# A change to a kernel

A Trainium2 kernel in raw Bass. Each change is traced through the code before it is run; then its result is given, and at the end why.

## The inputs

From the reference program:

~~~python
D_MODEL = 1024
BATCH = 1
SEQ = 512
DEPTH = 2
N_BRANCHES = 4
BRANCH_WIDTH = D_MODEL // 4
HEAD_DIM = 64
N_HEADS = BRANCH_WIDTH // HEAD_DIM
HGRN_CHUNK = 64
IDX_HEADS = 8
IDX_DIM = 32
TOPK_MAX = 256
Q_BLOCK = 128
ROPE_THETA = 10000.0
RWKV_W_LORA = 32
RWKV_A_LORA = 32
RWKV_V_LORA = 32
RWKV_G_LORA = 64
RWKV_COLS = 3 * BRANCH_WIDTH + RWKV_W_LORA + RWKV_A_LORA + RWKV_G_LORA
D_FF = 4 * D_MODEL
NORM_EPS = 1e-6
RWKV_GN_EPS = 64e-5
MASK_VALUE = -1e30
COL_SIZES = (
    BRANCH_WIDTH, BRANCH_WIDTH, BRANCH_WIDTH, BRANCH_WIDTH,
    BRANCH_WIDTH, BRANCH_WIDTH, BRANCH_WIDTH,
    IDX_HEADS * IDX_DIM, IDX_DIM, IDX_HEADS,
    RWKV_COLS,
    BRANCH_WIDTH, BRANCH_WIDTH, BRANCH_WIDTH, N_HEADS,
    N_BRANCHES * D_MODEL,
)
IN_COLS = sum(COL_SIZES)
kernel_name = 'hybrid_gated_hgrn2_dsa_rwkv7_fox'
F32 = jnp.float32
_drawn_inputs = setup_inputs
def setup_inputs(seed: int = 0) -> dict:
    key = jax.random.key(seed)
    ks = jax.random.split(key, 32)
    W = BRANCH_WIDTH
    def nrm(k, shape, scale):
        return scale * jax.random.normal(k, shape, F32)
    def gain(k, n):
        return 1.0 + nrm(k, (DEPTH, n), 0.02)
    return {
        'x': nrm(ks[0], (BATCH, SEQ, D_MODEL), 1.0),
        'norm_mix_pre': gain(ks[1], D_MODEL),
        'norm_mix_post': gain(ks[2], D_MODEL),
        'norm_mlp_pre': gain(ks[3], D_MODEL),
        'norm_mlp_post': gain(ks[4], D_MODEL),
        'w_in': nrm(ks[5], (DEPTH, D_MODEL, IN_COLS), D_MODEL ** -0.5),
        'w_branch': nrm(ks[6], (DEPTH, N_BRANCHES, W, D_MODEL), W ** -0.5),
        'w_out': nrm(ks[7], (DEPTH, D_MODEL, D_MODEL), D_MODEL ** -0.5),
        'hgrn_lb_logits': nrm(ks[8], (DEPTH, W), 1.0),
        'hgrn_norm_w': gain(ks[9], HEAD_DIM),
        'fox_f_bias': 2.0 + nrm(ks[10], (DEPTH, N_HEADS), 0.5),
        'rwkv_mu': jax.random.uniform(ks[11], (DEPTH, RWKV_COLS), F32),
        'rwkv_w0': -3.0 + nrm(ks[12], (DEPTH, W), 1.0),
        'rwkv_w2': nrm(ks[13], (DEPTH, RWKV_W_LORA, W), 0.5 * RWKV_W_LORA ** -0.5),
        'rwkv_a0': nrm(ks[14], (DEPTH, W), 0.5),
        'rwkv_a2': nrm(ks[15], (DEPTH, RWKV_A_LORA, W), RWKV_A_LORA ** -0.5),
        'rwkv_g2': nrm(ks[16], (DEPTH, RWKV_G_LORA, W), RWKV_G_LORA ** -0.5),
        'rwkv_k_k': 0.85 + nrm(ks[17], (DEPTH, W), 0.05),
        'rwkv_k_a': 1.0 + nrm(ks[18], (DEPTH, W), 0.05),
        'rwkv_r_k': nrm(ks[19], (DEPTH, N_HEADS, HEAD_DIM), 0.1),
        'rwkv_ln_w': gain(ks[20], W),
        'rwkv_ln_b': nrm(ks[21], (DEPTH, W), 0.02),
        'rwkv_v0': nrm(ks[22], (DEPTH - 1, W), 0.5),
        'rwkv_v1': nrm(ks[23], (DEPTH - 1, W, RWKV_V_LORA), W ** -0.5),
        'rwkv_v2': nrm(ks[24], (DEPTH - 1, RWKV_V_LORA, W), RWKV_V_LORA ** -0.5),
        'w_up': nrm(ks[25], (DEPTH, D_MODEL, D_FF), D_MODEL ** -0.5),
        'w_down': nrm(ks[26], (DEPTH, D_FF, D_MODEL), D_FF ** -0.5),
    }
def setup_inputs(seed=0):
    import zlib
    import numpy as np
    out = dict(_drawn_inputs(seed))
    spreads = {}
    factors = {'norm_mlp_pre': 2.72,
     'norm_mlp_post': 2.907,
     'hgrn_norm_w': 13.517,
     'rwkv_ln_w': 19.107,
     'rwkv_ln_b': 18.539,
     'norm_mix_post': 2.749,
     'fox_f_bias': 5.521,
     'rwkv_r_k': 4.058}
    for name, (base, spread) in spreads.items():
        noise = np.random.default_rng([zlib.crc32(name.encode()), seed]).standard_normal(out[name].shape)
        drawn = base * np.exp(spread * noise) if base else spread * noise
        out[name] = jnp.asarray(drawn.astype(out[name].dtype))
    for name, factor in factors.items():
        out[name] = (out[name] * factor).astype(out[name].dtype)
    return out
~~~

## The kernel

This version passes the check below. Parts that the changes do not touch are left out, as marked.

~~~python
import numpy as np
import concourse.bass as bass
from concourse import mybir
from contextlib import ExitStack
LAYERS, T, D = 2, 512, 1024
P = 128
KT = D // P
W = D // 4
HD = 64
H = W // HD
NT = T // P
FT = W // P
IH, IDIM, TOPK = 8, 32, min(256, T // 4)
DFF = 4 * D
QUARTERS = 4
EPS, GN_EPS = 1e-6, 64e-5
NEG = -8e30
TAKEN = -3e38
CH = KT * P
CHM = CH + FT * P
A_Q, A_F, A_I, A_G = 0, 256, 512, 768
B_Q, B_K, B_V, B_IQ, B_IK, B_IW = 1024, 1280, 1536, 1792, 2048, 2080
C_R, C_K, C_V, C_L = 2088, 2344, 2600, 2856
D_Q, D_K, D_V, D_F, GATE = 2984, 3240, 3496, 3752, 3756
SM_IK, SM_F, SM_IW = 0, 32, 64
PROJ_A = (("aq", "fm", 2), ("af", "fm", 2), ("ai", "tm", 2), ("ag", "fm", 2))
PROJ_B = (("bs", "fm", 1), ("bq", "fm", 2), ("bk", "fm", 2), ("biq", "fm", 2), ("bv", "tm", 2))
PROJ_C = (("cr", "fm", 2), ("ck", "fm", 2), ("cv", "fm", 2), ("cl", "fm", 1))
PROJ_D = (("dq", "fm", 2), ("dk", "fm", 2), ("dv", "tm", 2))
DENSE = []
# ... lines 31 to 39 left out
INDEX = {(n, i): k for k, (n, i, _, _) in enumerate(DENSE)}
TAKEN_BY = {e: [sum(x[3] == e for x in DENSE[:k + 1]) for k in range(MLP0)] for e in ("act", "dve")}
ACT0, DVE0 = TAKEN_BY["act"][-1], TAKEN_BY["dve"][-1]
CHUNK_OF = [sum(not x[0].startswith("branch") for x in DENSE[:k + 1]) - 1 for k in range(MLP0)]
LAST_OF_CHUNK = {c: k for k, c in enumerate(CHUNK_OF)}
MLP_CHUNK0 = CHUNK_OF[-1] + 1
CHUNKS = MLP_CHUNK0 + 16 * QUARTERS
NA, NB, NC, ND = (sum(n for _, _, n in x) for x in (PROJ_A, PROJ_B, PROJ_C, PROJ_D))
RUNS = (("proj", 0, 0, NA + NB + NC), ("merge", 0, NA + NB + NC, 2 * KT), ("proj", NA + NB + NC, NA + NB + NC + 2 * KT, ND),
# ... lines 49 to 56 left out
    at = 0
    def place(key, steps, limit):
        nonlocal at
        at = max(at, min(at + steps, END[INDEX[limit]]))
        reach[key], taken[key], gated[key] = at, at - TAKE_LAG, at - GATE_LAG
    def all_of(key, last):
        nonlocal at
        end = END[INDEX[last]]
        at = max(at, end)
        reach[key], taken[key], gated[key] = at, max(end, at - TAKE_LAG), max(end, at - GATE_LAG)
# ... lines 67 to 106 left out
TAKE_LAG, GATE_LAG = 4, 8
FILL = {"a_level": (8, 8, 8, 8, 8, 8, 8, 8), "a_keys": 2, "a_chunk": 2, "a_norm": 4, "b_rope": 2, "b_ix": 1, "b_topk": 5,
        "b_att": (1, 1), "c_start": 8, "c_prep": (4, 4, 4, 20), "c_mask": 3, "c_level": (1, 1), "c_out": (2, 2, 2), "c_norm": 4,
        "d_prep": 20, "d_att": (0, 0)}
REACH, TAKEN_TO, GATED_TO = schedule()
# ... lines 112 to 117 left out
NPAR = _n
PAR = NPAR + 256 + 64 + 256
# ... lines 120 to 124 left out
NCON = _n
LEVELS = [2 ** i for i in range(7)]
def constants():
# ... lines 128 to 133 left out
    def rot(dim):
        half, r = dim // 2, j % dim
        return np.where((r < half) & (i == j + half), -1.0, 0.0) + np.where((r >= half) & (i == j - half), 1.0, 0.0)
# ... lines 137 to 156 left out
    for k, dim in enumerate((HD, IDIM)):
        inv = (1.0 / (np.float32(10000.0) ** (np.arange(0, dim, 2, dtype=np.float32) / np.float32(dim)))).astype(np.float32)
        ang = np.arange(T, dtype=np.float32)[None, :] * inv[:, None]
        rope[:, 2 * k] = np.tile(np.cos(ang), (2 * P // dim, 1))
        rope[:, 2 * k + 1] = np.tile(np.sin(ang), (2 * P // dim, 1))
    return c, m.reshape(P, -1), rope.reshape(P, -1)
class Signal:
    def __init__(self, handle, name, per_layer):
        self.handle, self.name, self.per_layer, self.count = handle, name, per_layer, 0
    def at(self, layer, k):
        return self.handle, layer * self.per_layer + k
    def up(self, times=1):
        self.count += times
        return self.handle, 1
def trunk_kernel(nc, x_in, wproj, wmerge, wrest, par_in, con_in, mask_in, rope_in, out):
    f32, f32r, u8 = mybir.dt.float32, mybir.dt.float32r, mybir.dt.uint8
    ALU, ACT, AX = mybir.AluOpType, mybir.ActivationFunctionType, mybir.AxisListType
    nc.disable_value_cache = True
    MUL, ADD, SUB = ALU.mult, ALU.add, ALU.subtract
    ctx = ExitStack()
    with ctx:
        def sb(name, shape, dt=f32):
            return ctx.enter_context(nc.sbuf_tensor(name, shape, dt))
        signals = []
        def signal(name, per_layer):
            signals.append(Signal(ctx.enter_context(nc.semaphore(name)), name, per_layer))
            return signals[-1]
# ... lines 184 to 191 left out
        acc = slab[:, 16:20, :].rearrange("p a (t n) -> p (a t) n", n=T)
# ... lines 193 to 198 left out
        tmp = sb("tmp", [P, 4, T])
        rstd = sb("rstd", [P, T])
# ... lines 201 to 206 left out
        ps = [ctx.enter_context(nc.psum_tensor(f"bank{i}", [P, 512], f32)) for i in range(8)]
        def S(i, half=None):
            v = slab[:, i, :].rearrange("p (t n) -> p t n", t=FT)
            return v if half is None else v[:, half, :]
        def C(name, lo=0, hi=P, n=P):
            return con[lo:hi, CC[name]:CC[name] + n]
        def pcol(name, i=0, lo=0, hi=P):
            return par[lo:hi, PC[name] + i:PC[name] + i + 1]
        def heads(ap):
            return ap.rearrange("p (h t) -> p h t", h=H)
        def over_heads(ap):
            return ap[:, None, :].to_broadcast([P, H, P])
        def halves(ap, n, half):
            return ap.rearrange("p (b two n) -> p b two n", two=2, n=n)[:, :, half, :]
        def packed(ap, n):
            return ap.rearrange("p (b n) -> p b n", n=n)
        def level_half(side, k, n, half):
            m = (side * len(LEVELS) + k) * P
            v = halves(msk[:, m:m + P], n, half)
            return v[:, None, :, :].to_broadcast([P, H, P // (2 * n), n])
        def level(side, k):
            m = (side * len(LEVELS) + k) * P
            return over_heads(msk[:, m:m + P])
        def half(i):
            return slab[:, i // 2, (i % 2) * T:(i % 2 + 1) * T]
# ... lines 232 to 236 left out
        once = ctx.enter_context(nc.semaphore("tables_loaded"))
        x_loaded = ctx.enter_context(nc.semaphore("x_loaded"))
        masks_ready = ctx.enter_context(nc.semaphore("masks_ready"))
        cleared = ctx.enter_context(nc.semaphore("buffers_cleared"))
        carrier = ctx.enter_context(nc.semaphore("wait_carrier"))
        stored = ctx.enter_context(nc.semaphore("out_stored"))
        rope_in_ = signal("rope_loaded", 16)
        w_arrived = [ctx.enter_context(nc.semaphore(f"weights_arrived_{s}")) for s in range(2)]
        par_loaded = signal("params_loaded", 16)
        x_tiles = signal("x_updated", 2 * KT)
        X0 = KT + 1
        dense_done = signal("dense_done", MLP0 + 16 * QUARTERS)
        w_hi_done = signal("weights_hi_ready", CHUNKS)
        w_split = signal("weights_split", CHUNKS)
        act_took = signal("act_took_dense", ACT0 + 8 * QUARTERS)
        dve_took = signal("dve_took_dense", DVE0 + 8 * QUARTERS)
        dve_step = signal("dve_step", 245)
        act_step = signal("act_step", 8)
        squared = signal("squared", 4 * KT)
        sumsq = signal("sum_of_squares", 4 * KT)
        rstd_done = signal("rstd_by_exp", 4)
        h_raw = signal("h_ready", 2 * KT)
        h_hi = signal("h_hi_ready", 2 * KT)
        h_ready = signal("h_split", 2 * KT)
        a_prep = signal("a_gate_logit_ready", 1)
        a_ln = signal("a_log_gate_ready", 1)
        a_diff = signal("a_decay_exponents_ready", 8)
        a_exp = signal("a_decays_ready", 9)
        a_ops = signal("a_level_operands_ready", 9)
# ... lines 266 to 347 left out
        ONCE = 16 * 2
        @block.sync
        def _(sp):
            sp.dma_start(con[:, :], con_in).then_inc(once, 16)
            NM = 2 * len(LEVELS) * P
            sp.dma_start(slab[:, 0:2, :].rearrange("p a n -> p (a n)")[:, 0:NM], mask_in).then_inc(once, 16)
            sp.dma_start(x[:, :, :].rearrange("p k t -> p (k t)"), x_in).then_inc(x_loaded, 16)
            with sp.Fori(0, LAYERS) as layer:
                for name, at, first, count in RUNS:
                    src, size, per_layer = {"proj": (wproj, CH, NA + NB + NC + ND), "merge": (wmerge, CHM, 4 * KT),
                                            "rest": (wrest, CH, KT + 16 * QUARTERS)}[name]
                    with sp.Fori(0, count // 2) as pair:
                        for s in range(2):
                            row = sp.snap(layer * per_layer + 2 * pair + (at + s))
                            need = sp.snap(layer * CHUNKS + 2 * pair + (first + s + 1))
                            sp.wait_ge(w_split.handle, need)
                            sp.dma_start(wsl[:, s, 0:size],
                                         src[bass.ds(row, 1)].rearrange("a p n -> (a p) n")).then_inc(w_arrived[s], 16)
            sp.wait_ge(x_tiles.handle, LAYERS * 2 * KT + X0)
            sp.dma_start(out, x[:, :, :].rearrange("p k t -> p (k t)")).then_inc(stored, 16)
            sp.wait_ge(stored, 16)
        @block.tensor
        def _(pe):
# ... lines 371 to 373 left out
            with pe.Fori(0, LAYERS) as L:
                step = [0]
                def product3(o_, stat, mov, first, last):
                    mm(o_, stat[0], mov[0], start=first, stop=False)
                    mm(o_, stat[0], mov[1], start=False, stop=False)
                    return mm(o_, stat[1], mov[0], start=False, stop=last)
                def weights(c, off, k):
                    w0 = off + k * P
                    return [w[:, c % 2, w0:w0 + P] for w in wsp]
                def begin(d):
                    name, i, _, _ = DENSE[d]
                    n = int(name[-1]) if name.startswith("branch") else None
                    if n is None:
                        pe.wait_ge(*w_split.at(L, CHUNK_OF[d] + 3))
                    elif i == 0:
                        pe.wait_ge(*(y_ready.at(L, n // 2 + 1) if n % 2 == 0 else at_o.at(L, (n // 2 + 1) * NT)))
                    if d >= 4:
                        taker = DENSE[d - 4][3]
                        pe.wait_ge(*{"act": act_took, "dve": dve_took}[taker].at(L, TAKEN_BY[taker][d - 4]))
                def dense(place_):
                    for s_ in range(step[0], REACH[place_]):
                        d = sum(e <= s_ for e in END)
                        name, i, kind, _ = DENSE[d]
                        k = s_ - (END[d - 1] if d else 0)
                        if k == 0:
                            begin(d)
                        if d == 0:
                            pe.wait_ge(*h_ready.at(L, k + 1))
                        if name == "out" and i == 0:
                            pe.wait_ge(*m_split.at(L, k + 1))
                        o_ = ps[(BANK0 + d) % 4]
                        if kind == "tm":
                            tt, first_k = k // 2, k % 2 * (KT // 2)
                            for k_ in range(first_k, first_k + KT // 2):
                                ins = product3(o_[:, tt * P:(tt + 1) * P], [h[:, k_, tt * P:(tt + 1) * P] for h in hn],
                                               weights(CHUNK_OF[d], 0, k_), k_ == 0, k_ == KT - 1)
                        elif name.startswith("branch"):
                            ins = product3(o_[:, :], weights(CHUNK_OF[d], CH, k), [v[:, int(name[-1]) % 2, k, :] for v in y],
                                           k == 0, k == FT - 1)
                        else:
                            ins = product3(o_[:, :], weights(CHUNK_OF[d], 0, k),
                                           [v[:, k, :] for v in (u if name == "out" else hn)], k == 0, k == KT - 1)
                        if s_ + 1 == END[d]:
                            ins.then_inc(*dense_done.up())
                            if name == "out" and i:
                                norm_sum(1, i - 1)
                    step[0] = REACH[place_]
                def norm_sum(j, m):
                    pe.wait_ge(*squared.at(L, j * KT + m + 1))
                    mm(ps[4][:, :], C("ones"), tmp[:, m % 2, :], start=m == 0, stop=m == KT - 1).then_inc(*sumsq.up())
                def norm_sums(j):
                    for m in range(KT):
                        norm_sum(j, m)
                def attention(which, q, k, v, pt):
                    base = 16 * which
                    def logits(i):
                        b, h = divmod(i, H)
                        lo = (h % 2) * HD
                        n = (b + 1) * P
                        if i >= 2:
                            pe.wait_ge(*at_mx.at(L, base + i - 1))
                        last = which == 0
                        ins = mm(ps[4 + i % 2][:, 0:n], q[lo:lo + HD, h // 2, b * P:(b + 1) * P],
                                 k[lo:lo + HD, h // 2, 0:n], start=True, stop=last)
                        if not last:
                            ins = mm(ps[4 + i % 2][:, b * P:n], C("ident"), C("cneg"), start=False, stop=True)
                        ins.then_inc(*at_lg.up())
                    def outputs(i):
                        b, h = divmod(i, H)
                        pe.wait_ge(*at_pt.at(L, base + i + 1))
                        if h == 0 and (b >= 2 or which):
                            pe.wait_ge(*at_o.at(L, which * NT + b - 1))
                        lo, o0 = (h % 2) * HD, b % 2 * 256 + h // 2 * P
                        for j in range(b + 1):
                            ins = mm(ps[7][lo:lo + HD, o0:o0 + P], v[:, j, h * HD:(h + 1) * HD],
                                     S(pt + i % 4 // 2, i % 2)[:, j * P:(j + 1) * P], start=j == 0, stop=j == b)
                        if h == H - 1:
                            ins.then_inc(*at_pv.up())
                    logits(0)
                    logits(1)
                    for i in range(16):
                        if i + 2 < 16:
                            logits(i + 2)
                        dense(("bd"[which] + "_att", i, 0))
                        pe.wait_ge(*at_p.at(L, base + i + 1))
                        if i:
                            pe.wait_ge(*at_pt.at(L, base + i))
                        for j in range(i // H + 1):
                            ins = pe.transpose(ps[6][:, j * P:(j + 1) * P], S(6 + i % 4 // 2, i % 2)[:, j * P:(j + 1) * P],
                                               C("ident"))
                        ins.then_inc(*at_tr.up())
                        if i:
                            outputs(i - 1)
                        dense(("bd"[which] + "_att", i, 1))
                    outputs(15)
                norm_sums(0)
                pe.wait_ge(*par_loaded.at(L, 16))
                dense("A")
# ... lines 472 to 501 left out
                AT = [slab[:, 16 + c // 2, (c % 2) * T:(c % 2 + 1) * T] for c in range(NT)]
# ... lines 503 to 528 left out
                pe.wait_ge(*y_ready.at(L, 1))
                pe.wait_ge(*act_took.at(L, TAKEN_BY["act"][INDEX[("bs", 0)]]))
                for tt in range(NT):
                    ins = pe.transpose(ps[7][:, tt * P:(tt + 1) * P], small[:, tt * P:(tt + 1) * P], C("ident"))
# ... lines 533 to 601 left out
                RT, AA, KK, BB = S(6), S(7), S(8), S(5)
                tm = [slab[:, i, :].rearrange("p (c n) -> p c n", c=NT) for i in (1, 2, 4)]
                LTm, MTm, RBm, RKm, X_, XT_, R_, *PPs = c_halves
                for c in range(NT):
# ... lines 606 to 622 left out
                    for lv in range(1, 7):
# ... lines 624 to 632 left out
                        PP = PPs[lv % 2]
# ... lines 634 to 660 left out
                    U_ = R_[:, 256:512]
# ... lines 662 to 693 left out
                pe.wait_ge(*d_c.at(L, 1))
                for h in range(H):
                    mm(ps[4 + h][:, :], con[SM_F:SM_F + H, CC["sel"] + h:CC["sel"] + h + 1].to_broadcast([H, P]),
                       S(13, 1)[SM_F:SM_F + H, :], start=True, stop=True).then_inc(*d_bc.up())
                dense(("d_prep", 1))
                pe.wait_ge(*d_bcu.at(L, H))
                pe.wait_ge(*act_took.at(L, TAKEN_BY["act"][INDEX[("dv", 1)]]))
                attention(1, S(10), S(11), slab[:, 12, :].rearrange("p (c n) -> p c n", c=NT), 8)
                dense("rest")
                norm_sum(1, KT - 1)
                norm_sums(2)
                pe.sem_inc(carrier, 1)
                with pe.Fori(0, QUARTERS) as q:
                    for j in range(16):
                        up = j < 8
                        pe.wait_ge(*w_split.at(L, q * 16 + (MLP_CHUNK0 + j + 3)))
                        if j < 4:
                            pe.wait_ge(*dve_took.at(L, q * 8 + (DVE0 - 8 + j + 5)))
                        elif j < 12:
                            pe.wait_ge(*act_took.at(L, q * 8 + (ACT0 + j - 3)))
                        else:
                            pe.wait_ge(*dve_took.at(L, q * 8 + (DVE0 + j - 11)))
                        for k in range(KT):
                            if j == 0:
                                pe.wait_ge(*h_ready.at(L, KT + k + 1))
                            if j == 8:
                                pe.wait_ge(*u_ready.at(L, q * 8 + (4 + k + 1)))
                            ins = product3(ps[j % 4][:, :], weights(j, 0, k), [v[:, k, :] for v in (hn if up else u)],
                                           k == 0, k == KT - 1)
                        ins.then_inc(*dense_done.up(QUARTERS))
                norm_sums(3)
        @block.scalar
        def _(act):
            fn = act.activation
            def link(ins, sig=act_step):
                ins.then_inc(*sig.up())
                act.wait_ge(*sig.at(L, sig.count))
            act.wait_ge(once, ONCE)
            act.wait_ge(x_loaded, 16)
            act.wait_ge(cleared, 1)
            with act.Fori(0, LAYERS) as L:
                def hi_part(c):
                    act.wait_ge(w_arrived[c % 2], L * (8 * CHUNKS) + 16 * (c // 2 + 1))
                    if c >= 2:
                        act.wait_ge(*dense_done.at(L, LAST_OF_CHUNK[c - 2] + 1))
                    size = CHM if DENSE[LAST_OF_CHUNK[c]][0].startswith("branch") else CH
                    fn(wsp[0][:, c % 2, 0:size], wsl[:, c % 2, 0:size], ACT.Copy).then_inc(*w_hi_done.up())
                def copy(o_, scale=1.0):
                    return lambda b_: fn(o_, b_, ACT.Copy, scale=scale)
                def tokens(slab_i, i):
                    return lambda b_: fn(slab[:, slab_i, :].rearrange("p (c n) -> p c n", c=NT)[:, :, i * P:(i + 1) * P],
                                         b_.rearrange("p (c n) -> p c n", c=NT), ACT.Copy)
                def forget(i):
                    def go(b_):
                        fn(S(2, i), b_, ACT.Sigmoid)
                        return fn(S(1, i), b_, ACT.Sigmoid, scale=-1.0)
                    return go
                def out_gate(i):
                    def go(b_):
                        fn(S(3, i), b_, ACT.Copy)
                        return fn(S(19, i), b_, ACT.Sigmoid)
                    return go
                to_sbuf = {"aq": lambda i: copy(S(0, i), HD ** -0.5), "af": forget, "ai": lambda i: tokens(4, i),
# ... lines 757 to 762 left out
                def take(place_):
                    while place[0] < MLP0:
# ... lines 765 to 768 left out
                            break
                        act.wait_ge(*dense_done.at(L, d + 1))
                        b_ = ps[(BANK0 + d) % 4][:, :]
                        if gate:
                            g_ = TAKEN_BY["dve"][d + 1]
                            if g_ > 2:
                                act.wait_ge(*product.at(L, g_ - 2))
                            ins = fn(tmp[:, g_ % 2, :], b_, ACT.Sigmoid)
                        elif name == "out":
                            if i >= 2:
                                act.wait_ge(*sumsq.at(L, KT + i - 1))
                            else:
                                act.wait_ge(*product.at(L, 4 * KT))
                            fn(tmp[:, i % 2, :], b_, ACT.Square).then_inc(*squared.up())
                            ins = fn(mix[:, i, :], b_, ACT.Copy)
                        else:
                            ins = to_sbuf[name](i)(b_)
                        ins.then_inc(*act_took.up())
                        if gate:
                            act.wait_ge(*dense_done.at(L, d + 2))
                        if CHUNK_OF[d] + 2 < MLP_CHUNK0:
                            hi_part(CHUNK_OF[d] + 2)
                        place[0] = d + 1 + gate
                def norm_hi(j):
                    for m in range(KT):
                        act.wait_ge(*h_raw.at(L, j * KT + m + 1))
                        fn(hn[0][:, m, :], tmp[:, 2 + m % 2, :], ACT.Copy).then_inc(*h_hi.up())
                        if j == 0 and m == 2:
                            hi_part(1)
                def norm_rstd(j):
                    act.wait_ge(*sumsq.at(L, (j + 1) * KT))
                    link(fn(rstd[:, :], ps[4][:, :], ACT.Ln, scale=1.0 / D, bias=C("eps", n=1)))
                    fn(rstd[:, :], rstd[:, :], ACT.Exp, scale=-0.5).then_inc(*rstd_done.up())
                def attention(which, pt):
                    base = 16 * which
                    def transposed(i):
                        b = i // H
                        act.wait_ge(*at_tr.at(L, base + i + 1))
                        fn(S(pt + i % 4 // 2, i % 2)[:, 0:(b + 1) * P], ps[6][:, 0:(b + 1) * P], ACT.Copy)\
                            .then_inc(*at_pt.up())
                        take(("bd"[which] + "_att", i, 1))
                    for i in range(16):
                        b, h = divmod(i, H)
                        n = (b + 1) * P
                        buf = S(6 + i % 4 // 2, i % 2)
                        act.wait_ge(*at_mx.at(L, base + i + 1))
                        fn(buf[:, 0:n], buf[:, 0:n], ACT.Exp, scale=-1.0, bias=col[:, 1, i % 4:i % 4 + 1],
                           accum_out=col[:, 2, i % 4:i % 4 + 1]).then_inc(*at_ex.up())
                        if i:
                            transposed(i - 1)
                        if i % H == 1 and i > 1:
                            attn_out(which, i // H - 1)
                    transposed(15)
                    attn_out(which, NT - 1)
                def attn_out(which, b):
                    act.wait_ge(*at_pv.at(L, which * NT + b + 1))
                    if b == 0 and which:
                        act.wait_ge(*dense_done.at(L, INDEX[("branch1", KT - 1)] + 1))
                    fn(y[0][:, 1, :, b * P:(b + 1) * P], ps[7][:, b % 2 * 256:b % 2 * 256 + 256].rearrange("p (t n) -> p t n", t=FT),
                       ACT.Copy).then_inc(*y_hi.up())
                for m in range(KT):
                    act.wait_ge(*x_tiles.at(L, m + 2))
                    if m >= 2:
                        act.wait_ge(*sumsq.at(L, m - 1))
                    fn(tmp[:, m % 2, :], x[:, m, :], ACT.Square).then_inc(*squared.up())
                act.wait_ge(*x_tiles.at(L, X0))
                act.dma_start(par[:, :], par_in[bass.ds(L, 1)].rearrange("a p n -> (a p) n")).then_inc(par_loaded.handle, 16)
# ... lines 836 to 844 left out
                E = slab[:, 5, :]
# ... lines 846 to 864 left out
                for t in range(FT):
                    fn(S(19, t), S(18, t), ACT.Square).then_inc(*a_sq.up())
                take(("a_norm", 0))
                act.wait_ge(*a_var.at(L, 1))
# ... lines 869 to 926 left out
                X_, XT_, R_ = c_halves[4:7]
                for c in range(NT):
                    take(("c_mask", c))
                    for k_ in range(11):
                        act.wait_ge(*c_xx.at(L, 11 * c + k_ + 1))
                        n = LEVELS[k_ // 2 + 1]
                        tgt, bk, side = (X_, 5, 0) if k_ % 2 == 0 and k_ < 10 else (XT_, 6, 1)
                        fn(halves(tgt, n, side), packed(ps[bk][:, 0:256], n), ACT.Copy).then_inc(*c_xxu.up())
                        if k_ % 2 or k_ == 10:
# ... lines 936 to 950 left out
                for t in range(FT):
                    fn(S(5, t), S(3, t), ACT.Square).then_inc(*c_csq.up())
                take(("c_norm", 1))
                act.wait_ge(*c_vv.at(L, 1))
# ... lines 955 to 959 left out
                link(fn(s5, s5, ACT.Exp, scale=-1.0))
                fn(s5, s5, ACT.Ln, bias=C("ones", SM_F, SM_F + H, 1)).then_inc(*d_ln.up())
                take(("d_prep", 0))
                for h in range(H):
                    act.wait_ge(*d_bc.at(L, h + 1))
                    fn(S(14 + h // 2, h % 2), ps[4 + h][:, :], ACT.Copy).then_inc(*d_bcu.up())
                take(("d_prep", 1))
                attention(1, 8)
                take("rest")
                norm_rstd(1)
                for m in range(KT):
                    act.wait_ge(*x_tiles.at(L, X0 + m + 1))
                    if m >= 2:
                        act.wait_ge(*sumsq.at(L, 2 * KT + m - 1))
                    fn(tmp[:, m % 2, :], x[:, m, :], ACT.Square).then_inc(*squared.up())
                norm_rstd(2)
                norm_hi(1)
                with act.Fori(0, QUARTERS) as q:
                    for j in range(16):
                        c = MLP_CHUNK0 + j
                        act.wait_ge(w_arrived[c % 2], L * (8 * CHUNKS) + q * 128 + 16 * (c // 2 + 1))
                        act.wait_ge(*dense_done.at(L, q * 16 + (MLP0 + j - 1)))
                        fn(wsp[0][:, j % 2, 0:CH], wsl[:, j % 2, 0:CH], ACT.Copy).then_inc(*w_hi_done.up(QUARTERS))
                        if 2 <= j < 10:
                            m = j - 2
                            act.wait_ge(*u_ready.at(L, q * KT + m + 1))
                            fn(tmp[:, m % 4, :], ps[m % 4][:, :], ACT.Relu).then_inc(*act_took.up(QUARTERS))
                for m in range(KT):
                    act.wait_ge(*dve_took.at(L, DVE0 + 8 * 3 + m + 1))
                    if m >= 2:
                        act.wait_ge(*sumsq.at(L, 3 * KT + m - 1))
                    fn(tmp[:, m % 2, :], acc[:, m, :], ACT.Square).then_inc(*squared.up())
                norm_rstd(3)
        @block.gpsimd
        def _(pool):
            pool.memset(v1st[:, :, :], 0.0).then_inc(cleared, 1)
            pool.wait_ge(once, ONCE)
            pool.sem_inc(w_split.handle, 2)
            with pool.Fori(0, LAYERS) as L:
                def carry_wait():
                    pool.sem_inc(carrier, 1)
                def lo_part(c):
                    pool.wait_ge(*w_hi_done.at(L, c + 1))
                    size = CHM if DENSE[LAST_OF_CHUNK[c]][0].startswith("branch") else CH
                    raw, (hi, lo) = wsl[:, c % 2, 0:size], (w[:, c % 2, 0:size] for w in wsp)
                    pool.tensor_tensor(lo, raw, hi.bitcast(f32), SUB).then_inc(*w_split.up())
                for c in range(MLP_CHUNK0):
                    lo_part(c)
                    for d in range(MLP0):
                        if DENSE[d][0].startswith("branch") and CHUNK_OF[d] == c - 2:
                            i_ = TAKEN_BY["dve"][d] - 1
                            pool.wait_ge(*product.at(L, i_ + 1))
                            m = DENSE[d][1]
                            if DENSE[d][0] == "branch0":
                                carry_wait()
                                pool.tensor_copy(acc[:, m, :], tmp[:, 2 + i_ % 2, :]).then_inc(*merged.up())
                            else:
                                pool.tensor_tensor(acc[:, m, :], acc[:, m, :], tmp[:, 2 + i_ % 2, :], ADD)\
                                    .then_inc(*merged.up())
                pool.wait_ge(*m_split.at(L, KT))
                carry_wait()
                pool.memset(acc[:, :, :], 0.0).then_inc(*acc0.up())
                pool.wait_ge(*acc0.at(L, 1))
                for _ in range(4):
                    pool.sem_inc(*u_ready.up())
                with pool.Fori(0, QUARTERS) as q:
                    for j in range(16):
                        pool.wait_ge(*w_hi_done.at(L, q * 16 + (MLP_CHUNK0 + j + 1)))
                        pool.tensor_tensor(wsp[1][:, j % 2, 0:CH], wsl[:, j % 2, 0:CH], wsp[0][:, j % 2, 0:CH].bitcast(f32), SUB)\
                            .then_inc(*w_split.up(QUARTERS))
        @block.vector
        def _(dve):
            tt, ts, stt = dve.tensor_tensor, dve.tensor_scalar, dve.scalar_tensor_tensor
            def link(ins, sig=dve_step):
                ins.then_inc(*sig.up())
                dve.wait_ge(*sig.at(L, sig.count))
            dve.wait_ge(once, ONCE)
            dve.wait_ge(x_loaded, 16)
            dve.wait_ge(cleared, 1)
            NM = 2 * len(LEVELS) * P
# ... lines 1040 to 1042 left out
            with dve.Fori(0, LAYERS) as L:
                def carry_wait():
                    dve.sem_inc(carrier, 1)
                def norm_h(j, gain):
                    dve.wait_ge(*rstd_done.at(L, j + 1))
                    for m in range(KT):
                        n_ = j // 2 * KT + m
                        if m >= 2:
                            dve.wait_ge(*h_ready.at(L, n_ - 1))
                        stt(tmp[:, 2 + m % 2, :], x[:, m, :], pcol(gain, m), rstd[:, :], MUL, MUL).then_inc(*h_raw.up())
                        if m:
                            norm_lo(n_ - 1)
                    norm_lo(n_)
                def norm_lo(n_):
                    m = n_ % KT
                    dve.wait_ge(*h_hi.at(L, n_ + 1))
                    tt(hn[1][:, m, :], tmp[:, 2 + m % 2, :], hn[0][:, m, :].bitcast(f32), SUB).then_inc(*h_ready.up())
                def residual(j, src, gain):
                    dve.wait_ge(*rstd_done.at(L, j + 1))
                    base = dve_step.count
                    def add(m):
                        dve.wait_ge(*dve_step.at(L, base + m + 1))
                        tt(x[:, m, :], x[:, m, :], src[:, m, :], ADD).then_inc(*x_tiles.up())
                    for m in range(KT):
                        stt(src[:, m, :], src[:, m, :], pcol(gain, m), rstd[:, :], MUL, MUL).then_inc(*dve_step.up())
                        if m:
                            add(m - 1)
                    add(KT - 1)
                def split(src, hi, lo, sig):
                    link(dve.tensor_copy(hi, src))
                    tt(lo, src, hi.bitcast(f32), SUB).then_inc(*sig.up())
# ... lines 1074 to 1088 left out
                def split_merged(m):
                    dve.wait_ge(*merged.at(L, 3 * KT + m + 1))
                    split(acc[:, m, :], u[0][:, m, :], u[1][:, m, :], m_split)
                def blocks(ap, n):
                    return ap.rearrange("p (b two n) -> p b two n", two=2, n=n)
# ... lines 1094 to 1103 left out
                link(ts(lb[:, 1, :], lb[:, 0, :], -1.0, 1.0, MUL, ADD))
                dve.wait_ge(*act_took.at(L, TAKEN_BY["act"][INDEX[("ag", 1)]]))
                for t in range(FT):
                    ins = ts(S(1, t), S(1, t), lb[:, 1, t:t + 1], None, MUL)
# ... lines 1108 to 1119 left out
                AT = [slab[:, 16 + c // 2, (c % 2) * T:(c % 2 + 1) * T] for c in range(NT)]
                def exponents(n):
                    bb, ee = blocks(b_, n), blocks(E, n)
                    nb = FT * T // (2 * n)
                    beta = bb[:, :, 0, n - 1:n].to_broadcast([P, nb, n])
                    tt(ee[:, :, 0, :], beta, bb[:, :, 0, :], SUB)
                    tt(ee[:, :, 1, :], bb[:, :, 1, :], beta, SUB).then_inc(*a_diff.up())
# ... lines 1127 to 1166 left out
                gated("B")
                dve.wait_ge(*act_took.at(L, TAKEN_BY["act"][INDEX[("bv", 1)]]))
                dve.wait_ge(*rope_in_.at(L, 16))
                r_ = 0
# ... lines 1171 to 1184 left out
                def scores(b):
                    return S(4 + (b - 1) // 2, (b - 1) % 2)[:, 0:(b + 1) * P]
# ... lines 1187 to 1222 left out
                    def out_lo(b):
                        dve.wait_ge(*y_hi.at(L, which * NT + b + 1))
                        tb = slice(b * P, (b + 1) * P)
                        tt(y[1][:, 1, :, tb], ps[7][:, b % 2 * 256:b % 2 * 256 + 256].rearrange("p (t n) -> p t n", t=FT),
                           y[0][:, 1, :, tb].bitcast(f32), SUB).then_inc(*at_o.up())
                    def probs(i):
                        n = (i // H + 1) * P
                        buf = S(6 + i % 4 // 2, i % 2)[:, 0:n]
                        dve.wait_ge(*at_ex.at(L, base + i + 1))
                        link(dve.reciprocal(col[:, 6, i % 4:i % 4 + 1], col[:, 2, i % 4:i % 4 + 1]))
                        ts(buf, buf, col[:, 6, i % 4:i % 4 + 1], None, MUL).then_inc(*at_p.up())
# ... lines 1234 to 1253 left out
                gated("C")
                dve.wait_ge(*act_took.at(L, TAKEN_BY["act"][INDEX[("cl", 0)]]))
                for i, (s_, n_) in ((3, (15, 1)), (1, (13, 2)), (2, (14, 2)), (0, (12, 2))):
                    src = S(s_)[:, 0:n_, :]
# ... lines 1258 to 1320 left out
                    def by_parity(ap, par):
                        return ap.rearrange("p (t two n) -> p t two n", two=2, n=P)[:, :, par, :]
# ... lines 1323 to 1378 left out
                gated("D")
                dve.wait_ge(*dense_done.at(L, INDEX[("branch0", KT - 1)] + 1))
                split(S(3), y[0][:, 0, :, :], y[1][:, 0, :, :], y_ready)
                f_, t5, c5 = small[SM_F:SM_F + H, :], S(13, 0)[SM_F:SM_F + H, :], S(13, 1)[SM_F:SM_F + H, :]
# ... lines 1383 to 1388 left out
                dve.tensor_tensor_scan(c5, C("ones", SM_F, SM_F + H, P)[:, 0:1].to_broadcast([H, T]), t5, 0.0, MUL, ADD)\
# ... lines 1390 to 1400 left out
                with dve.Fori(0, QUARTERS) as q:
# ... lines 1402 to 1404 left out
                        def chained(ins, sig=dve_step):
                            per_quarter = 8 * 2 if sig is dve_step else 8
                            base_ = sig.count
                            ins.then_inc(*sig.up())
                            dve.wait_ge(*sig.at(L, q * per_quarter + base_ + 1))
# ... lines 1410 to 1412 left out
                    for m in range(KT):
                        dve.wait_ge(*dense_done.at(L, q * 16 + (MLP0 + 8 + m + 1)))
                        tt(acc[:, m, :], acc[:, m, :], ps[m % 4][:, :], ADD).then_inc(*dve_took.up(QUARTERS))
                dve_step.count += 3 * 16
                dve.wait_ge(*dve_took.at(L, DVE0 + 8 * QUARTERS))
# ... lines 1418 to 1422 left out
    def chunk(w):
        return w.reshape(-1, P, w.shape[1]).transpose(1, 0, 2).reshape(P, -1)
# ... lines 1425 to 1449 left out
        def put(name, v):
            v = v.reshape(-1, P).T
            par[l, :, PC[name]:PC[name] + v.shape[1]] = v
# ... lines 1453 to 1469 left out
def kernel(**inputs):
# ... lines 1471 to 1479 left out
    args = [nc.dram_tensor(k, v.shape, mybir.dt.from_np(v.dtype), kind="ExternalInput").ap() for k, v in arrays.items()]
    args.append(nc.dram_tensor("out", (P, KT * T), mybir.dt.float32, kind="ExternalOutput").ap())
# ... lines 1482 to 1486 left out
~~~

## The check

Each version is built for the chip and then run in the instruction-level simulator with its race detector on. The run must end, and the outputs must be finite and agree with the reference within bounds. A version can fail by a data race, a semaphore race, a deadlock, NaN or inf, wrong values, a read of memory that it has not written, or a refusal by the build. The simulator fills memory that was never written with NaN and refuses most reads of bytes that still belong to an earlier tile.

## Change 1, to the kernel above

~~~diff
--- before.py
+++ after.py
@@ -253,7 +253,9 @@
         dve_step = signal("dve_step", 245)
         act_step = signal("act_step", 8)
         squared = signal("squared", 4 * KT)
-        sumsq = signal("sum_of_squares", 4 * KT)
+        sumsq = signal("sum_of_squares", 2 * KT + 2)
+        SUMMED = (KT, KT + 1, 2 * KT + 1, 2 * KT + 2)
+        added = signal("squares_added", 2 * (KT - 1))
         rstd_done = signal("rstd_by_exp", 4)
         h_raw = signal("h_ready", 2 * KT)
         h_hi = signal("h_hi_ready", 2 * KT)
@@ -415,12 +417,13 @@
                                            [v[:, k, :] for v in (u if name == "out" else hn)], k == 0, k == KT - 1)
                         if s_ + 1 == END[d]:
                             ins.then_inc(*dense_done.up())
-                            if name == "out" and i:
-                                norm_sum(1, i - 1)
                     step[0] = REACH[place_]
                 def norm_sum(j, m):
                     pe.wait_ge(*squared.at(L, j * KT + m + 1))
                     mm(ps[4][:, :], C("ones"), tmp[:, m % 2, :], start=m == 0, stop=m == KT - 1).then_inc(*sumsq.up())
+                def norm_total(j):
+                    pe.wait_ge(*added.at(L, (j + 1) // 2 * (KT - 1)))
+                    mm(ps[4][:, :], C("ones"), rstd[:, :], start=True, stop=True).then_inc(*sumsq.up())
                 def norm_sums(j):
                     for m in range(KT):
                         norm_sum(j, m)
@@ -700,7 +703,7 @@
                 pe.wait_ge(*act_took.at(L, TAKEN_BY["act"][INDEX[("dv", 1)]]))
                 attention(1, S(10), S(11), slab[:, 12, :].rearrange("p (c n) -> p c n", c=NT), 8)
                 dense("rest")
-                norm_sum(1, KT - 1)
+                norm_total(1)
                 norm_sums(2)
                 pe.sem_inc(carrier, 1)
                 with pe.Fori(0, QUARTERS) as q:
@@ -721,7 +724,7 @@
                             ins = product3(ps[j % 4][:, :], weights(j, 0, k), [v[:, k, :] for v in (hn if up else u)],
                                            k == 0, k == KT - 1)
                         ins.then_inc(*dense_done.up(QUARTERS))
-                norm_sums(3)
+                norm_total(3)
         @block.scalar
         def _(act):
             fn = act.activation
@@ -775,11 +778,11 @@
                                 act.wait_ge(*product.at(L, g_ - 2))
                             ins = fn(tmp[:, g_ % 2, :], b_, ACT.Sigmoid)
                         elif name == "out":
-                            if i >= 2:
-                                act.wait_ge(*sumsq.at(L, KT + i - 1))
-                            else:
+                            if i >= 3:
+                                act.wait_ge(*added.at(L, i - 2))
+                            elif i:
                                 act.wait_ge(*product.at(L, 4 * KT))
-                            fn(tmp[:, i % 2, :], b_, ACT.Square).then_inc(*squared.up())
+                            fn(tmp[:, i % 2, :] if i else rstd[:, :], b_, ACT.Square).then_inc(*squared.up())
                             ins = fn(mix[:, i, :], b_, ACT.Copy)
                         else:
                             ins = to_sbuf[name](i)(b_)
@@ -796,7 +799,7 @@
                         if j == 0 and m == 2:
                             hi_part(1)
                 def norm_rstd(j):
-                    act.wait_ge(*sumsq.at(L, (j + 1) * KT))
+                    act.wait_ge(*sumsq.at(L, SUMMED[j]))
                     link(fn(rstd[:, :], ps[4][:, :], ACT.Ln, scale=1.0 / D, bias=C("eps", n=1)))
                     fn(rstd[:, :], rstd[:, :], ACT.Exp, scale=-0.5).then_inc(*rstd_done.up())
                 def attention(which, pt):
@@ -970,7 +973,7 @@
                 for m in range(KT):
                     act.wait_ge(*x_tiles.at(L, X0 + m + 1))
                     if m >= 2:
-                        act.wait_ge(*sumsq.at(L, 2 * KT + m - 1))
+                        act.wait_ge(*sumsq.at(L, SUMMED[1] + m - 1))
                     fn(tmp[:, m % 2, :], x[:, m, :], ACT.Square).then_inc(*squared.up())
                 norm_rstd(2)
                 norm_hi(1)
@@ -986,9 +989,9 @@
                             fn(tmp[:, m % 4, :], ps[m % 4][:, :], ACT.Relu).then_inc(*act_took.up(QUARTERS))
                 for m in range(KT):
                     act.wait_ge(*dve_took.at(L, DVE0 + 8 * 3 + m + 1))
-                    if m >= 2:
-                        act.wait_ge(*sumsq.at(L, 3 * KT + m - 1))
-                    fn(tmp[:, m % 2, :], acc[:, m, :], ACT.Square).then_inc(*squared.up())
+                    if m >= 3:
+                        act.wait_ge(*added.at(L, KT - 1 + m - 2))
+                    fn(tmp[:, m % 2, :] if m else rstd[:, :], acc[:, m, :], ACT.Square).then_inc(*squared.up())
                 norm_rstd(3)
         @block.gpsimd
         def _(pool):
@@ -1003,8 +1006,16 @@
                     size = CHM if DENSE[LAST_OF_CHUNK[c]][0].startswith("branch") else CH
                     raw, (hi, lo) = wsl[:, c % 2, 0:size], (w[:, c % 2, 0:size] for w in wsp)
                     pool.tensor_tensor(lo, raw, hi.bitcast(f32), SUB).then_inc(*w_split.up())
+                def add_square(j, m):
+                    pool.wait_ge(*squared.at(L, j * KT + m + 1))
+                    if m > 1:
+                        pool.wait_ge(*added.at(L, j // 2 * (KT - 1) + m - 1))
+                    pool.tensor_tensor(rstd[:, :], rstd[:, :], tmp[:, m % 2, :], ADD).then_inc(*added.up())
+                first_out = CHUNK_OF[INDEX[("out", 0)]]
                 for c in range(MLP_CHUNK0):
                     lo_part(c)
+                    if c - 2 > first_out:
+                        add_square(1, c - 2 - first_out)
                     for d in range(MLP0):
                         if DENSE[d][0].startswith("branch") and CHUNK_OF[d] == c - 2:
                             i_ = TAKEN_BY["dve"][d] - 1
@@ -1016,6 +1027,8 @@
                             else:
                                 pool.tensor_tensor(acc[:, m, :], acc[:, m, :], tmp[:, 2 + i_ % 2, :], ADD)\
                                     .then_inc(*merged.up())
+                for m in (KT - 2, KT - 1):
+                    add_square(1, m)
                 pool.wait_ge(*m_split.at(L, KT))
                 carry_wait()
                 pool.memset(acc[:, :, :], 0.0).then_inc(*acc0.up())
@@ -1027,6 +1040,8 @@
                         pool.wait_ge(*w_hi_done.at(L, q * 16 + (MLP_CHUNK0 + j + 1)))
                         pool.tensor_tensor(wsp[1][:, j % 2, 0:CH], wsl[:, j % 2, 0:CH], wsp[0][:, j % 2, 0:CH].bitcast(f32), SUB)\
                             .then_inc(*w_split.up(QUARTERS))
+                for m in range(1, KT):
+                    add_square(3, m)
         @block.vector
         def _(dve):
             tt, ts, stt = dve.tensor_tensor, dve.tensor_scalar, dve.scalar_tensor_tensor
~~~

### Trace

1. The diff, hunk by hunk.
- Signals: `sumsq` goes from 4*KT to 2*KT+2 per layer. `SUMMED = (8, 9, 17, 18)` and the semaphore `added` (14 per layer) are new.
- PE: `norm_sum(1, i - 1)` leaves `dense`. `norm_total` waits on `added` and multiplies ones by `rstd` into `ps[4]`, replacing the sums of norms 1 and 3.
- ACT `take`, name "out": square 0 goes to `rstd`, the others to `tmp[:, i % 2]`, with waits on `product` and `added`.
- ACT `norm_rstd` and the norm 2 squares use the new `sumsq` numbering.
- ACT final squares: m = 0 goes to `rstd`, and m >= 3 waits on `added`.
- Pool: `add_square` sums `tmp[:, m % 2]` into `rstd`, for m = 1..7 of norms 1 and 3.

2. Do the counts close over a layer? On PE, `norm_sums(0)` gives 8, `norm_total(1)` gives 1, `norm_sums(2)` gives 8 and `norm_total(3)` gives 1, so 18 = 2*KT+2. The running totals 8, 9, 17, 18 equal `SUMMED`. ACT still increments `squared` 8 times per norm, so 32 = 4*KT. `added` depends on the trip count of the pool loop, taken next.

3. Which m does the pool loop reach? "rest" weights hold `KT + 16 * QUARTERS` rows, so the out products own 8 chunks. With F = `first_out`, `MLP_CHUNK0 = CHUNK_OF[-1] + 1` is F+8, with out as the last dense group. The condition `c - 2 > first_out` first holds at c = F+3 and gives m = 1. The last trip, c = F+7, gives m = 5. The following loop does m = 6 and 7. That is 7 for norm 1, plus `range(1, KT)` = 7 for norm 3, so 14 as declared. `norm_total(1)` waits for 7 and `norm_total(3)` for (4//2)*7 = 14. Both are the last addition of their norm.

4. Can the pool, held in `add_square`, starve the weight splitting and close a cycle? At c = F+2+m the pool first does `lo_part(c)`, whose `w_hi_done` comes from `hi_part(c)`. ACT issues that after taking chunk c-2 = F+m, so after square m. The wait `squared.at(L, 8 + m + 1)` is therefore one that ACT has already passed in program order, and it needs no further pool work.
In the other direction, ACT at out i waits `added.at(L, i - 2)`:
- i = 3 needs add 1, at c = F+3. Its `hi_part(F+3)` came after out 1.
- i = 5 needs add 3, at c = F+5, whose hi part followed out 3.
- i = 7 needs add 5, at c = F+7, whose hi part followed out 5, since F+7 < `MLP_CHUNK0`.

Each is earlier in ACT's stream. PE at out 7 needs the split of chunk F+7, and `lo_part` precedes `add_square` 5 in that trip. Additions 6 and 7 need squares 6 and 7, whose weights are all split by then. No cycle.

5. Does the delayed pool memset block anything? `pool.memset(acc...)` now follows addition 7. That addition needs ACT squares, PE products and `m_split`, none of which needs `acc0` or the MLP's `u_ready`. Its guard `m_split.at(L, KT)` is unchanged. ACT's first four relus still wait for the pool's four `u_ready` increments, so the meaning of the count is preserved. Closed.

6. Is `rstd` free when out 0 writes it? Out 0 no longer waits on `product`. The earlier contents were read by `norm_h(0)`: `stt(... rstd[:, :], MUL, MUL).then_inc(*h_raw.up())`. ACT waited for all eight in `norm_hi` before the dense work. Could hidden Vector code use `rstd` as scratch later? Out 0's `dense_done` depends on all `m_split` increments, which Vector issues after its earlier work, and the Trainium skill states that Vector's queue is strict FIFO. No printed line uses `rstd` between those points.

7. Are `tmp[0]` and `tmp[1]` free for squares 1 and 2? Earlier, i = 0 took `product.at(L, 4 * KT)`. Now i = 1 takes it through `elif i`, before writing `tmp[1]`, and i = 2 takes it before writing `tmp[0]`. All Vector reads of the gate sigmoids are finished. At i = 3, `tmp[1]` is reused after `added` 1, which read square 1. At i = 4, `tmp[0]` waits for 2, and at i = 7 `tmp[1]` waits for 5. The distance matches the two slots.

8. Does the pool read complete values? For m = 1 it waits for `squared` 10, which only ACT can raise and which needs both square 0 in `rstd` and square 1 in `tmp[1]`. For m = 2 it waits for `squared` 11 and `added` 1. The last, m = 7, waits for 16 and 6. The wait on `added` orders each read of `rstd` after the previous pool write. A Pool add of fp32 SBUF operands touches no PSUM and is legal. No lost update.

9. Is the new matmul legal and ordered? `rstd` is `[P, T]` fp32 in SBUF, 512 columns, like the former `tmp` operand, and the output fills one 2 KiB bank. The definition of `mm` lies in left-out lines, but the dtypes it receives are the same. `start=True, stop=True` overwrites `ps[4]`. Its last attention reader is Vector, and PE passed the final `at_p` waits before `dense("rest")`. ACT then waits for `sumsq` 9 before Ln overwrites `rstd`, so PE's read and all pool reads before it are finished.

10. Norm 2: ACT writes `tmp[0]` and `tmp[1]` for m = 0 and 1 after `norm_rstd(1)`. The pool's reads of squares 6 and 7 are ordered through `added` 7, PE and `sumsq` 9. At m = 2 it waits 9+1 = 10, the sum of square 0. At m = 7 it waits 15, the sum of square 5. `norm_sum(2, 0)` rewrites `ps[4]` only after `squared` 17, raised after ACT read the bank. Closed.

11. Norm 3: ACT writes `rstd` at m = 0. The readers in `norm_h(2)` were awaited through `h_raw` 16 in `norm_hi(1)`. `tmp[1]` and `tmp[0]` at m = 1 and 2 held relu outputs, and the `dve_took` wait of quarter 3 places Vector past those reads. At m = 3 the wait is 7+1 = 8, the first addition of this norm, and at m = 7 it is 12. The pool at m = 1 waits for `squared` 26, both first squares. `norm_total(3)` waits for 14 and raises `sumsq` to 18. It overwrites `ps[4]` after the Ln of norm 2, because its additions follow later ACT squares.

12. Across layers: layer 1 writes `tmp[0]` after `norm_rstd(3)` waited for 18, hence after all pool reads. `at` adds layer*18 and layer*14, which equal the real totals. Pool reaches `add_square(3, ...)` after its inner loop, when all splits are issued, so MLP weights do not depend on it.

13. Values: the sum over eight squares is made elementwise, then over partitions by one matmul, and scaled by 1/D as before. Only fp32 rounding order changes. One more semaphore is taken. The full list is partly left out, so the total cannot be formed.

14. Weighing: the riskiest new access is the ACT write of square 0 into `rstd` without a direct wait. It is closed by `act.wait_ge(*h_raw.at(L, j * KT + m + 1))`. The riskiest new wait is `added.at(L, i - 2)` against the pool's chunk loop, closed by the order in step 4. What remains is unseen use of `sumsq` and the semaphore total. The forecast is that the version passes.

Verdict before the run: it passes the check (chance of passing: 91 in 100).

### Result

The version passed the check.

## Why change 1 passed

A near version failed with a data race:

~~~text
RaceCondition: Single-core race (core 0)
READ(rstd) without proper synchronization with prior op WRITE(rstd) which is Pool instruction #105, but this READ is only synchronized with Pool instructions through #103.
Prior Instruction I-11273 :  PL TensorTensor wait:S[squared]>=R[Pool_tmp_11270] out=[dt.float32@rstd_set:[[512, 128], [1, 512]]] in=[dt.float32@rstd_set:[[512, 128], [1, 512]], dt.float32@tmp_set+512:[[2048, 128], [1, 512]]] op=AluOpType.add  update:S[squares_added]++1
[cut]
~~~

From that version to this one:

~~~diff
--- before.py
+++ after.py
@@ -1009,4 +1009,6 @@
                 def add_square(j, m):
                     pool.wait_ge(*squared.at(L, j * KT + m + 1))
+                    if m > 1:
+                        pool.wait_ge(*added.at(L, j // 2 * (KT - 1) + m - 1))
                     pool.tensor_tensor(rstd[:, :], rstd[:, :], tmp[:, m % 2, :], ADD).then_inc(*added.up())
                 first_out = CHUNK_OF[INDEX[("out", 0)]]
~~~

Each Pool add is a read-modify-write of `rstd`: it reads the partial sum that the preceding add wrote. The wait on `squared` covers what ACT wrote, but not the preceding add. The next square may be finished while the previous add is still writing. The guard `pool.wait_ge(*added.at(L, j // 2 * (KT - 1) + m - 1))` under `if m > 1:` supplies the missing order. It runs from 1 at m = 2 to 6 at m = 7 in norm 1, and from 8 to 13 in norm 3. At m = 1 `rstd` holds ACT's square 0, and `squared` covers it.

The near version lacks just those two lines. Its message names a `rstd` write by a Pool add that waits on `squared` alone and reads `tmp_set+512`, the odd slot. The later read is synchronized only through Pool #103, not #105. The message cuts off before the reader; likely it is the next add. PE's `norm_total` waits for all 7 or 14 additions.

The rule comes from the message and the repair together: a Pool read of what the previous Pool instruction wrote needs a completion wait or an explicit drain to pass the race detector. The Trainium skill's GPSIMD page also says that consecutive Pool instructions are no barrier between the cores. ACT's reuse of the two `tmp` slots is held by `added.at(L, i - 2)`, and by the matching wait in norm 3.

The trace in hindsight. The forecast was right. Step 8 decided it, with "the wait on `added` orders each read of `rstd` after the previous pool write"; the near version's failure confirms that this line is needed. Recounted: `sumsq` 18, `added` 14, last chunk-loop add m = 5, norm 3 waits 8 to 12 on ACT. Step 14 ranked ACT's write of square 0 as riskiest, while the near version's run points to the Pool chain of step 8. Steps 6, 9 and 13 rested partly on left-out lines: Vector's scratch use, `mm`, and the semaphore total. The result settles them for the simulator, along with the deadlock question of steps 4 and 5. No run on a chip is shown.

To carry over. When a sum is moved to Pool as in-place adds in SBUF, check that each add after the first is ordered behind the completion of the previous add to the same tile, by a wait (its own or through another engine) or an explicit drain, as well as behind its new operand.
